# A change to a kernel

A Trainium2 kernel in raw Bass. Each change is traced through the code before it is run; then its result is given, and at the end why.

## The inputs

From the reference program:

~~~python
D_MODEL = 1024
BATCH = 1
SEQ = 256
DEPTH = 2
D_MIX = D_MODEL
HEAD_DIM = 64
A_HEADS = 6
A_DIM = A_HEADS * HEAD_DIM
IDX_HEADS = 4
IDX_DIM = 64
TOPK_MAX = 256
Q_BLOCK = 128
B_HEADS = 6
B_DK = 64
B_DV = 64
B_DIM = B_HEADS * B_DV
HGRN_CHUNK = 64
C_GROUPS = 4
C_DIM = D_MIX - A_DIM - B_DIM
C_GROUP_DIM = C_DIM // C_GROUPS
C_CHUNK = 128
ROPE_THETA = 10000.0
F_DENSE = 2816
N_EXPERTS = 8
TOP_K = 2
F_EXPERT = 3584
N_DENSE = (DEPTH + 1) // 2
N_MOE = DEPTH // 2
EPS = 1e-6
IN_WIDTHS = (A_DIM, HEAD_DIM, HEAD_DIM, IDX_HEADS * IDX_DIM, IDX_DIM, IDX_HEADS, B_HEADS * B_DK, B_HEADS * B_DK, B_HEADS * B_DV, B_HEADS * B_DV, 2 * C_DIM)
IN_DIM = sum(IN_WIDTHS)
N_HEADS = 16
HEAD_DIM_2 = D_MODEL // N_HEADS
HD = N_HEADS * HEAD_DIM_2
ROT_DIM = HEAD_DIM_2 // 4
ROPE_THETA_2 = 500000.0
N_KV_GROUPS = 2
HEADS_PER_GROUP = N_HEADS // N_KV_GROUPS
CMP_LEN = 32
CMP_STRIDE = 16
CMP_HIDDEN = 256
SLC_LEN = 64
SLC_TOPK = 16
WIN = 512
D_FF = 2816
CONV_W = 3
RMS_EPS = 1e-6
def setup_inputs(seed=0):
    out = dict(first_inputs(seed))
    for name, value in second_inputs(seed + 1).items():
        if name != "x":
            out[name + "_2"] = value
    return out
def setup_inputs(seed=0):
    import zlib
    import numpy as np
    out = dict(_drawn_inputs(seed))
    spreads = {}
    factors = {'hgrn_out_norm': 5.776,
     'gmlp_vnorm_g': 6.969,
     'gmlp_vnorm_b': 5.397,
     'gmlp_b_s': 8.0,
     'a_norm_2': 4.771,
     'a_b_f_2': 2.905,
     'a_q_gain_2': 8.0,
     'a_k_gain_2': 7.431,
     'kv_norm_2': 8.0,
     'kc_pe_2': 8.0,
     'vc_pe_2': 62.87,
     'kc_gain_2': 22.422,
     'ks_gain_2': 8.0,
     'kw_gain_2': 8.0,
     'b_norm_2': 8.0,
     'b_b_gate_2': 47.689,
     'b_q_gain_2': 8.0,
     'f_norm_2': 2.732,
     'f_conv_b_2': 5.722}
    for name, (base, spread) in spreads.items():
        noise = np.random.default_rng([zlib.crc32(name.encode()), seed]).standard_normal(out[name].shape)
        drawn = base * np.exp(spread * noise) if base else spread * noise
        out[name] = __import__('jax').numpy.asarray(drawn.astype(out[name].dtype))
    for name, factor in factors.items():
        out[name] = (out[name] * factor).astype(out[name].dtype)
    return out
~~~

## The kernel

This version passes the check below. Parts that the changes do not touch are left out, as marked.

~~~python
from contextlib import ExitStack, contextmanager
import numpy as np
import concourse.bass as bass
from concourse import mybir
F32 = mybir.dt.float32
F32R = mybir.dt.float32r
I32 = mybir.dt.int32
U32 = mybir.dt.uint32
ALU = mybir.AluOpType
ACT = mybir.ActivationFunctionType
AX = mybir.AxisListType
P = 128
D = 1024
KC = D // P
T = 256
TB = T // P
HD = 64
# ... lines 18 to 29 left out
FA_DIM = 3 * D + HEADS2
# ... lines 31 to 34 left out
FG = 512
NT = FG // P
DG = 256
RAW = 6
HI = 4
SLOT = 2048
LEVELS = 7
AQ, AK, AV, IQ, IK, IW, BQ, BF, BI, BG, CU = 0, 384, 448, 512, 768, 832, 836, 1220, 1604, 1988, 2372
C_ID = 0
# ... lines 44 to 85 left out
        self.parts, self.nth, self.first, self.last, self._at = [], [], [], [], []
# ... lines 87 to 113 left out
    def got(self, sem, k=1):
        self.waited[sem] = self.waited.get(sem, 0) + k
        return self._value(self.waited[sem], sem)
    def sent(self, sem, k=1):
        self.signalled[sem] = self.signalled.get(sem, 0) + k
        return self._value(self.signalled[sem], sem)
    @contextmanager
    def loop(self, n, rates):
        before = (dict(self.waited), dict(self.signalled))
# ... lines 123 to 131 left out
def build(nc, a, consts, out):
    with ExitStack() as ctx:
        def semaphore(name):
            return ctx.enter_context(nc.semaphore(name))
# ... lines 136 to 157 left out
        overflow_pass, main_pass = Routed("over"), Routed("main")
        raw_full = [semaphore(f"raw_full{r}") for r in range(RAW)]
# ... lines 160 to 168 stand in the diff
        conv_free = semaphore("conv_free")
        cmp_free = semaphore("cmp_free")
        w_used = semaphore("w_used")
# ... lines 172 to 188 left out
        act_hi = semaphore("act_hi")
# ... lines 190 to 197 stand in the diff
        lb_ln = semaphore("lb_ln")
# ... lines 199 to 225 left out
        lin_evac = semaphore("lin_evac")
        rows_ready = semaphore("rows_ready")
# ... lines 228 to 235 left out
        cond_cols = semaphore("cond_cols")
# ... lines 237 to 257 left out
        dve_step = semaphore("dve_step")
# ... lines 259 to 273 stand in the diff
        ld_ws = semaphore("ld_ws")
        def sb(name, shape, dt=F32):
            return ctx.enter_context(nc.sbuf_tensor(name, shape, dt))
        with nc.sbuf_tensor("raw", [P, RAW, SLOT], F32) as raw:
            pass
        w_lo = sb("w_lo", [P, RAW, SLOT], F32R)
# ... lines 280 to 286 stand in the diff
        X = sb("X", [P, TB, D])
        with nc.sbuf_tensor("Z", [P, TB * FA_DIM], F32) as Zf:
            pass
        Z_lo = sb("Z_lo", [P, TB * FA_DIM], F32R)
        with nc.sbuf_tensor("mix", [P, TB, D], F32) as mix:
# ... lines 292 to 296 left out
        with nc.sbuf_tensor("arena", [P, 11520], F32) as arena:
            pass
        arena_r = sb("arena_r", [P, 11520], F32R)
        ps = ctx.enter_context(nc.psum_tensor("ps", [P, 8, 512], F32))
        ident = const[:, C_ID:C_ID + P]
# ... lines 302 to 305 left out
        H = Zf[:, 2048:4096].rearrange("p (b n) -> p b n", b=TB)
        H_lo = Z_lo[:, 2048:4096].rearrange("p (b n) -> p b n", b=TB)
        gain = Zf[:, 4096:5120]
# ... lines 309 to 319 left out
        sm = Cut(small)
        sumsq = sm(2)
        rstd = sm(2)
# ... lines 323 to 347 left out
        iw_half = sm(8, b=2)
        fa_logf = sm(32, b=2)
# ... lines 350 to 355 stand in the diff
# ... lines 356 to 426 left out
# ... lines 427 to 433 stand in the diff
# ... lines 434 to 481 left out
        def rows(w, c0, nk, f0, nf):
            return w[c0 * P:(c0 + nk) * P, f0:f0 + nf].rearrange("(k p) f -> p k f", p=P)
        def linear_slots(w, n):
            got = []
            for f0 in range(0, n, FG):
                nf = min(FG, n - f0)
                nk = KC if nf <= FG // 2 else KC // 2
                got += [(nk, nf, rows(w, c, nk, f0, nf)) for c in range(0, KC, nk)]
            return got
        block = ctx.enter_context(nc.Block())
# ... lines 492 to 505 stand in the diff
            s["kv"] = linear_slots(a["kv_w_2"], KV_DIM)
# ... lines 507 to 509 left out
            s["nsa_in"] = linear_slots(a["b_w_in_2"][0], NSA_DIM)
            s["nsa_out"] = linear_slots(a["b_w_out_2"][0], D)
# ... lines 512 to 518 stand in the diff
# ... lines 519 to 521 left out
        def gate_slot(g):
            return max(0, 3 * g - 1)
        LEN, BASE = [], {}
        for name in ORDER:
# ... lines 526 to 530 left out
            else:
# ... lines 532 to 541 stand in the diff
            got, sent = counts.got, counts.sent
            n = 0
            def load(src, nk, nf):
                nonlocal n
                r = n % RAW
                if n >= RAW:
                    sp.wait_ge(w_used, n - RAW + 1)
                dst = raw[:, r, 0:nk * nf].rearrange("p (k f) -> p k f", k=nk)
                sp.dma_start(dst, src).then_inc(raw_full[r], 16)
                n += 1
            def dense(wg, wu, wd):
                def down(g):
                    load(rows(wd, 2 * g, 2, 0, D), 2, D)
                for g in range(N_GROUPS):
                    load(rows(wg, 0, KC, g * DG, DG), KC, DG)
                    load(rows(wu, 0, KC, g * DG, DG), KC, DG)
                    if g:
                        down(g - 1)
                down(N_GROUPS - 1)
# ... lines 561 to 605 left out
            sp.dma_start(out[0].rearrange("(b p) n -> p b n", p=P), X[:, :, :]).then_inc(stored, 16)
            sp.wait_ge(stored, 16)
        @block.gpsimd
        def _(pool):
            counts = Counts(pool)
            got, sent = counts.got, counts.sent
            def load(dst, src, sem, **how):
# ... lines 613 to 624 stand in the diff
            load(posi[:, 2:4], a["positions_2"][0].rearrange("(b p) -> p b", p=P), ld_late,
# ... lines 626 to 628 left out
            load(router, a["moe_w_router"][0].rearrange("(c p) e -> p c e", p=P), ld_first)
# ... lines 630 to 658 stand in the diff
                load(dst, a[name][0].partition_broadcast(P), ld_lp)
# ... lines 660 to 679 left out
        def _(act):
# ... lines 681 to 695 left out
            def upto(k):
                while n[0] <= min(k, stop[0] - 1):
                    split()
            def linear(name):
                upto(BASE[name] + len(SL[name]) - 1 + HI - 1)
# ... lines 701 to 745 left out
            def to_columns(first=0, bank=0):
                for k in range(first // 2, 4):
                    c = max(first, 2 * k)
                    act.wait_ge(tr_psum, got(tr_psum))
                    act.activation(xT_hi[:, c:2 * k + 2, :],
                                   ps[:, bank + k, :].rearrange("p (k t) -> p k t", k=2)[:, c - 2 * k:2, :],
                                   ACT.Copy).then_inc(xT_hi_ready, 1)
            def square_sums(src):
                for b in range(TB):
                    act.wait_ge(x_ready, got(x_ready))
                    act.activation(H[:, b, :], src[:, b, :], ACT.Square, accum_out=sumsq[:, b:b + 1]).then_inc(sumsq_ready, 1)
            def root(x, times=1):
                for _ in range(times):
                    act.wait_ge(root_in, got(root_in))
                    act.activation(x, x, ACT.Sqrt).then_inc(root_out, 1)
            def norm(bank=0):
                square_sums(X)
                root(rstd)
                to_columns(bank=bank)
# ... lines 765 to 811 left out
            def dense(name, conv):
                for g in range(N_GROUPS):
# ... lines 814 to 816 left out
                    if conv:
                        act.wait_ge(conv_done, got(conv_done))
                        gate = cgate[:, h:h + 512]
                    else:
# ... lines 821 to 826 stand in the diff
                        act.wait_ge(w_used, BASE[name] + gate_slot(g - 1) + 3)
# ... lines 828 to 835 stand in the diff
# ... lines 836 to 839 left out
            def second_sines():
                act.wait_ge(angles_ready, got(angles_ready))
                for s in (sin2, cos2):
# ... lines 843 to 878 stand in the diff
# ... lines 879 to 893 left out
                if l:
# ... lines 895 to 904 stand in the diff
# ... lines 905 to 911 left out
# ... lines 912 to 924 stand in the diff
                    act.activation(H_hi[:, :, :], H[:, :, :], ACT.Copy).then_inc(rows_high, 1)
# ... lines 926 to 947 left out
# ... lines 948 to 954 stand in the diff
                root(stat_a)
# ... lines 956 to 959 left out
            def conv_layer(name):
                act.wait_ge(conv_tr, got(conv_tr))
                act.activation(convT, ps[:, 7, 0:176], ACT.Copy).then_inc(conv_sb, 1)
# ... lines 963 to 1000 left out
        def _(pe):
# ... lines 1002 to 1010 left out
            def three(out_, lh, ll, rh, rl, start, stop):
# ... lines 1012 to 1018 stand in the diff
                while i < len(slots):
                    nk, nf, _ = slots[i]
                    per = KC // nk
                    if gi >= 2:
                        pe.wait_ge(lin_evac, got(lin_evac))
                    for part in range(per):
# ... lines 1025 to 1037 stand in the diff
                    if gi in between:
                        between[gi]()
# ... lines 1040 to 1062 stand in the diff
            due = []
            def columns(c):
# ... lines 1065 to 1071 stand in the diff
                    for k in range(first // 2, 4):
                        for c in range(max(first, 2 * k), 2 * k + 2):
                            last = pe.transpose(ps[:, bank + k, (c % 2) * T + b * P:(c % 2) * T + (b + 1) * P],
# ... lines 1075 to 1082 stand in the diff
                def transposed(i):
# ... lines 1084 to 1140 left out
                if rows_made is not None:
                    pe.wait_ge(lin_evac, rows_made)
                for k in range(n + 4):
# ... lines 1144 to 1146 left out
                        scores(k)
# ... lines 1148 to 1154 stand in the diff
                        for c in range(KC):
# ... lines 1156 to 1159 left out
                    last.then_inc(w_used, 1)
                def down(g):
# ... lines 1162 to 1171 left out
                    last.then_inc(w_used, 1)
# ... lines 1173 to 1178 stand in the diff
            def experts(to):
                def rows_slot(e, bank, part):
# ... lines 1181 to 1186 left out
                    last.then_inc(w_used, 1)
# ... lines 1188 to 1258 left out
            pe.wait_ge(ld_ident, 16)
            pe.wait_ge(cond_silu, got(cond_silu))
            pe.transpose(ps[:, 7, 0:KC], cond_rows, ident[0:KC, 0:KC]).then_inc(cond_tr, 1)
# ... lines 1262 to 1272 stand in the diff
                    for i, col in enumerate([AQ, AQ + P, AQ + 2 * P, None, IQ, IQ + P, None]):
                        for b in range(TB):
# ... lines 1275 to 1281 stand in the diff
                    for h in range(IDX_HEADS):
                        last = pe.matmul(ps[:, 4 + 2 * b + h % 2, (h // 2) * 256:(h // 2) * 256 + W],
                                         of_head(headsT, h)[:, 4 + h // 2, b * P:(b + 1) * P],
# ... lines 1285 to 1293 stand in the diff
                     [lambda c: z[:, c, AV:AV + HD]], None)
# ... lines 1295 to 1343 left out
                for h in range(B_HEADS):
                    v = [z[:, b, BI + h * HD:BI + (h + 1) * HD] for b in range(TB)]
                    A = [h_A[:, (h % 2 * 6 + h // 2 * TB + b) * P:][:, 0:P] for b in range(TB)]
                    pe.matmul(ps[:, 6, h * HD:(h + 1) * HD], A[0], v[0], start=True, stop=True)
# ... lines 1348 to 1354 stand in the diff
                pe.transpose(ps[:, 1, 0:4], bs_rows, ident[0:4, 0:4]).then_inc(ws_tr, 1)
# ... lines 1356 to 1362 left out
# ... lines 1363 to 1373 stand in the diff
                        for x in (xT_hi, xT_lo):
# ... lines 1375 to 1509 left out
        def _(dve):
# ... lines 1511 to 1523 left out
            def upto(k):
                while n[0] <= min(k, stop[0] - 1):
                    split()
            def step(ins):
                ins.then_inc(dve_step, 1)
                dve.wait_ge(dve_step, sent(dve_step))
            def tt(o, x, y, op):
                step(dve.tensor_tensor(o, x, y, op))
# ... lines 1532 to 1536 left out
            def stt(o, x, s, y, op0, op1):
                step(dve.scalar_tensor_tensor(o, x, s, y, op0, op1))
# ... lines 1539 to 1553 left out
            def to_columns(first=0, bank=0):
                for k in range(first // 2, 4):
                    c = max(first, 2 * k)
                    dve.wait_ge(xT_hi_ready, got(xT_hi_ready))
                    dve.tensor_tensor(xT_lo[:, c:2 * k + 2, :],
                                      ps[:, bank + k, :].rearrange("p (k t) -> p k t", k=2)[:, c - 2 * k:2, :],
                                      xT_hi[:, c:2 * k + 2, :].bitcast(F32), ALU.subtract).then_inc(xT_ready, 1)
# ... lines 1561 to 1568 left out
            def inv_rms():
                dve.wait_ge(sumsq_ready, got(sumsq_ready, 2))
                inv_root(rstd, sumsq, D)
            def gain_loaded():
                gains[0] += 16
                dve.wait_ge(ld_gain, gains[0])
            def scale_with_gain():
                gain_loaded()
                stt(mod[:, 1, :], mod[:, 1, :], 1.0, gain, ALU.add, ALU.mult)
            def norm_rows(adaptive):
                scale = mod[:, 1, :] if adaptive else gain
                for b in range(TB):
                    last = dve.scalar_tensor_tensor(H[:, b, :], X[:, b, :], rstd[:, b:b + 1], scale, ALU.mult, ALU.mult)
                    if adaptive:
                        step(last)
                        last = dve.tensor_tensor(H[:, b, :], H[:, b, :], mod[:, 0, :], ALU.add)
                    last.then_inc(rows_ready, 1)
                    dve.wait_ge(rows_ready, sent(rows_ready))
            def norm():
                inv_rms()
                gain_loaded()
                norm_rows(False)
                to_columns(bank=4)
# ... lines 1592 to 1595 left out
                def evac(gi, bank, f, nf):
                    step(dve.tensor_copy(z[:, 0, f:f + nf], ps[:, bank, 0:nf]))
                    dve.tensor_copy(z[:, 1, f:f + nf], ps[:, bank + 1, 0:nf]).then_inc(lin_evac, 1)
                    dve.wait_ge(lin_evac, sent(lin_evac))
                return evac
            def into_residual(gate):
                def evac(gi, bank, f, nf):
# ... lines 1603 to 1613 left out
# ... lines 1614 to 1657 stand in the diff
                step(dve.tensor_copy(posf[:, 0:2], posi[:, 0:2]))
                for b in range(TB):
                    angles(posf[:, b:b + 1], const[:, C_INV1:C_INV1 + 32], 32, sin1[:, b, :], cos1[:, b, :])
                beat().then_inc(angles_ready, 1)
# ... lines 1662 to 1672 left out
            def beat():
                return dve.tensor_copy(tick[:, 1:2], tick[:, 0:1])
# ... lines 1675 to 1747 left out
            def dense(name, conv):
                for g in range(N_GROUPS):
# ... lines 1750 to 1769 left out
                    else:
                        upto(k + 1 + 2)
# ... lines 1772 to 1785 stand in the diff
                iota = const[:, C_IOTA:C_IOTA + P]
                def product(k):
                    dve.wait_ge(w_used, k + 1)
# ... lines 1789 to 1856 left out
            def add_gated(of):
                for b in range(TB):
                    tt(acc[:, b, :].rearrange("p (k n) -> p k n", k=2), of(b),
                       mod[:, 2, :].rearrange("p (k n) -> p k n", k=2), ALU.mult)
# ... lines 1861 to 1873 stand in the diff
                z = zrows(IN_DIM)
# ... lines 1875 to 2003 left out
                dve.tensor_tensor(V, V, vn_b.unsqueeze(1).to_broadcast([P, TB, C_DIM]), ALU.add).then_inc(v_normed, 1)
                dve.wait_ge(v_normed, sent(v_normed))
                dve.wait_ge(ld_ws, 32 * (l + 1))
                dve.tensor_tensor(ws, ws, const[:, C_M01:C_M01 + P].unsqueeze(1).to_broadcast([P, 4, P]), ALU.mult).then_inc(ws_masked, 1)
                dve.wait_ge(ws_masked, sent(ws_masked))
# ... lines 2009 to 2016 stand in the diff
# ... lines 2017 to 2026 left out
                dve.tensor_tensor(mix[:, :, 2 * BD:D], g_t, z[:, :, CU:CU + C_DIM], ALU.mult).then_inc(rows_ready, 1)
                dve.wait_ge(rows_ready, sent(rows_ready))
                beat().then_inc(lp_free, 1)
                dve.wait_ge(lp_free, sent(lp_free))
                beat().then_inc(gain_free, 1)
                dve.wait_ge(gain_free, sent(gain_free))
# ... lines 2033 to 2057 stand in the diff
                    stop[0] = ROUTED + EARLY_LO
                    dve.wait_ge(rows_high, 1)
                    dve.tensor_tensor(H_lo[:, :, :], H[:, :, :], H_hi[:, :, :].bitcast(F32), ALU.subtract).then_inc(rows_low, 1)
# ... lines 2061 to 2100 left out
                    with dve.Else():
                        for sem, total, more in ((w_lo_ready, ROUTED + EARLY_LO - len(WHOLE), MOE_SLOTS), (dve_step, made, added)):
                            dve.wait_ge(sem, total)
                            dve.sem_inc(sem, more)
# ... lines 2105 to 2110 stand in the diff
            dve.wait_ge(ld_gain, gains[0])
# ... lines 2112 to 2115 left out
            beat().then_inc(gain_free, 1)
# ... lines 2117 to 2318 left out
~~~

## The check

Each version is built for the chip and then run in the instruction-level simulator with its race detector on. The run must end, and the outputs must be finite and agree with the reference within bounds. A version can fail by a data race, a semaphore race, a deadlock, NaN or inf, wrong values, a read of memory that it has not written, or a refusal by the build. The simulator fills memory that was never written with NaN and refuses most reads of bytes that still belong to an earlier tile.

## Change 1, to the kernel above

~~~diff
--- before.py
+++ after.py
@@ -160,9 +160,11 @@
         w_lo_ready = semaphore("w_lo_ready")
         result = semaphore("result")
         gain_free = semaphore("gain_free")
-        bias_taken = semaphore("bias_taken")
-        own_gate_taken = semaphore("own_gate_taken")
-        bias_free = semaphore("bias_free")
+        vec_rows = semaphore("vec_rows")
+        vec_wide = semaphore("vec_wide")
+        vec_made = semaphore("vec_made")
+        vec_clear = semaphore("vec_clear")
+        ld_bias = [semaphore(f"ld_bias{i}") for i in range(2)]
         lp_free = semaphore("lp_free")
         lb_free = semaphore("lb_free")
         ws_free = semaphore("ws_free")
@@ -190,8 +192,6 @@
         angles_ready = semaphore("angles_ready")
         sines = semaphore("sines")
         cond_silu = semaphore("cond_silu")
-        cond_ready = semaphore("cond_ready")
-        cond_hi = semaphore("cond_hi")
         lb_diff = semaphore("lb_diff")
         lb_exp = semaphore("lb_exp")
         lb_sum = semaphore("lb_sum")
@@ -259,15 +259,12 @@
         stored = semaphore("stored")
         ld_first = semaphore("ld_first")
         ld_late = semaphore("ld_late")
-        ada_sums = semaphore("ada_sums")
-        cond_wide_ready = semaphore("cond_wide_ready")
         ld_cond = semaphore("ld_cond")
         ld_ident = semaphore("ld_ident")
         ld_const = semaphore("ld_const")
         ld_conv = semaphore("ld_conv")
         ld_cmp = semaphore("ld_cmp")
         ld_gain = semaphore("ld_gain")
-        ld_mod = semaphore("ld_mod")
         ld_x = semaphore("ld_x")
         ld_lb = semaphore("ld_lb")
         ld_lp = semaphore("ld_lp")
@@ -280,7 +277,7 @@
         w_hi = sb("w_hi", [P, HI, SLOT], F32R)
         xT_hi = sb("xT_hi", [P, KC, T], F32R)
         xT_lo = sb("xT_lo", [P, KC, T], F32R)
-        with nc.sbuf_tensor("cond_wide", [P, KC, P], F32) as cond_wide, nc.sbuf_tensor("gate_sums", [P, D], F32) as gate_sums:
+        with nc.sbuf_tensor("vec", [P, 2, FG], F32) as vec:
             pass
         aT_hi = sb("aT_hi", [P, NT, T], F32R)
         aT_lo = sb("aT_lo", [P, NT, T], F32R)
@@ -350,6 +347,7 @@
         fa_c = sm(32, b=2)
         bsT = sm(4)
         condT = sm(8)
+        two_rows = sm(1)
         ar = Cut(arena)
         mod = ar(3 * D, m=3)
         a1 = ar.at
@@ -427,7 +425,6 @@
         zn = Zf[:, TB * KV_DIM:TB * (KV_DIM + NSA_DIM)].rearrange("p (b n) -> p b n", b=TB)
         gain_n = Zf[:, 5120:6144]
         logits_of = arena[0:N_EXPERTS, 7424:7424 + T]
-        bias_late = arena[:, 8448:8448 + 3 * D]
         blk_hl = [[x[:, 2 * i:2 * i + 2, :].rearrange("p a t -> p (a t)")[:, 0:480] for x in (aT_hi, aT_lo)]
                   for i in range(2)]
         def pairs_of(bank):
@@ -492,14 +489,10 @@
         def linears():
             s = {}
             for l in range(2):
-                for half in range(2):
-                    s[f"ada{l}{half}"] = linear_slots(a["w_ada"][l, :, half * 3 * D:(half + 1) * 3 * D], 3 * D)
+                for v in range(6):
+                    s[f"ada{l}{v}"] = [(2, D, rows(a["w_ada"][l], 2 * q, 2, v * D, D)) for q in range(KC // 2)]
                 s[f"in{l}"] = linear_slots(a["w_in"][l], IN_DIM)
                 s[f"out{l}"] = linear_slots(a["w_out"][l], D)
-                s[f"own{l}"] = s[f"ada{l}0"][8:]
-                s[f"ada{l}0"] = s[f"ada{l}0"][:8]
-                s[f"gate{l}"] = s[f"ada{l}1"][10:]
-                s[f"ada{l}1"] = s[f"ada{l}1"][:10]
             s["fa_in"] = linear_slots(a["a_w_in_2"][0], FA_DIM)
             s["fa_in"] = s["fa_in"][-1:] + s["fa_in"][:-1]
             s["fa_out"] = linear_slots(a["a_w_out_2"][0], D)
@@ -512,7 +505,8 @@
             return s
         SL = linears()
         N_GROUPS = F_DENSE // DG
-        ORDER = ["ada00", "own0", "in0", "ada01", "out0", "gate0", "ffn0", "ada10", "own1", "in1", "ada11", "out1", "gate1", "over", "moe",
+        ORDER = ["ada01", "ada00", "in0", "ada02", "ada04", "ada03", "ada05", "out0", "ada11", "ffn0", "ada10", "in1",
+                 "ada12", "ada14", "ada13", "ada15", "out1", "over", "moe",
                  "fa_in", "fa_out", "conv0", "kv", "nsa_in", "kc", "vc", "nsa_out", "conv1"]
         E_GROUPS = F_EXPERT // FG
         GROUPS = [(e, g) for e in range(N_EXPERTS) for g in range(E_GROUPS)]
@@ -532,10 +526,12 @@
                 LEN += [SLOT] * (3 * N_GROUPS)
         ROUTED = BASE["over"]
         EARLY, EARLY_HI, EARLY_LO = RAW, HI, 2
-        WHOLE = [BASE[name] + i for name in ("own0", "ada01", "gate0", "own1", "ada11", "gate1") for i in range(len(SL[name]))]
-        WHOLE_BANKS = [0, 1, 2, 3, 4, 7]
-        def whole_slot(l, i):
-            return BASE[f"ada{l}1"] + i if i < 10 else BASE[f"gate{l}"] + i - 10
+        VECTORS = [name for name in ORDER if name.startswith("ada")]
+        WHOLE = [BASE[name] + i for name in VECTORS for i in range(len(SL[name]))]
+        VEC_BANK = [0, 1, 0, 1, 0, 4, 5, 0, 0, 1, 0, 4]
+        WIDE_BANK = [4, 2, 2, 2, 2, 6, 4, 2, 2, 2, 2, 6]
+        def vec_used(i):
+            return BASE[VECTORS[i]] + len(SL[VECTORS[i]])
         @block.sync
         def _(sp):
             counts = Counts(sp)
@@ -613,12 +609,17 @@
                 pool.dma_start(dst, src, **how).then_inc(sem, 16)
             load(cond_rows, a["c"][0].rearrange("(k p) -> k p", p=P), ld_cond)
             load(ident, consts[:, C_ID:C_ID + P], ld_ident)
+            def bias_rows(i):
+                l, v = int(VECTORS[i][3]), int(VECTORS[i][4])
+                load(vec[32:P:64, i % 2, :], a["b_ada"][l, v * D:(v + 1) * D].rearrange("(s f) -> s f", s=2), ld_bias[i % 2])
+            pool.wait_ge(vec_clear, 1)
+            bias_rows(0)
+            bias_rows(1)
+            pool.wait_ge(raw_full[1], 16)
+            load(X[:, :, :], a["x"][0].rearrange("(b p) n -> p b n", p=P), ld_x)
             pool.wait_ge(raw_full[3], 16)
-            load(arena[:, 0:3 * D], a["b_ada"][0, 0:3 * D].partition_broadcast(P), ld_mod)
-            load(X[:, :, :], a["x"][0].rearrange("(b p) n -> p b n", p=P), ld_x)
+            load(gain, a["g_norm_mix"][0].partition_broadcast(P), ld_gain)
             pool.wait_ge(raw_full[1], 32)
-            load(gain, a["g_norm_mix"][0].partition_broadcast(P), ld_gain)
-            pool.wait_ge(raw_full[5], 32)
             load(const[:, P:C_END], consts[:, P:C_END], ld_const)
             load(posi[:, 0:2], a["positions"][0].rearrange("(b p) -> p b", p=P), ld_first,
                  allow_slow_non_contiguous=True)
@@ -630,29 +631,31 @@
             def gain_row(src):
                 pool.wait_ge(gain_free, got(gain_free))
                 load(gain, src.partition_broadcast(P), ld_gain)
-            def ada_bias(l, half):
-                if half == 0:
-                    pool.wait_ge(bias_taken, got(bias_taken))
-                else:
-                    pool.wait_ge(bias_free, got(bias_free))
-                load(bias_late, a["b_ada"][l, half * 3 * D:(half + 1) * 3 * D].partition_broadcast(P),
-                     ld_mod)
+            def next_bias(i):
+                pool.wait_ge(vec_wide, i - 1)
+                bias_rows(i)
             for l in range(2):
                 if l:
                     gain_row(a["g_norm_mix"][l])
-                    ada_bias(l, 0)
                     pool.wait_ge(lp_free, got(lp_free))
                 load(onorm, a["hgrn_out_norm"][l].partition_broadcast(P), ld_lp)
                 load(vn_g, a["gmlp_vnorm_g"][l].partition_broadcast(P), ld_lp)
                 load(vn_b, a["gmlp_vnorm_b"][l].partition_broadcast(P), ld_lp)
                 if l:
+                    pool.wait_ge(w_used, BASE["ffn0"] + 3 * N_GROUPS)
+                    pool.memset(vec[:, :, :], 0.0).then_inc(vec_clear, 1)
+                    pool.wait_ge(vec_clear, 2)
+                    next_bias(7)
                     pool.wait_ge(lb_free, got(lb_free))
                     load(lb_rows, a["hgrn_lb_logits"].partition_broadcast(P), ld_lb)
+                for i in range(6 * l + 2, 6 * l + 6):
+                    next_bias(i)
                 pool.wait_ge(ws_free, got(ws_free))
                 load(ws, a["gmlp_w_s"][l].rearrange("g t s -> t g s"), ld_ws)
                 load(bs_rows, a["gmlp_b_s"][l], ld_ws)
-                ada_bias(l, 1)
                 gain_row(a["g_norm_ffn"][l])
+                if l == 0:
+                    next_bias(6)
             gain_row(a["g_final"])
             pool.wait_ge(lp_free, got(lp_free))
             for dst, name in ((qg, "a_q_gain_2"), (kg, "a_k_gain_2"), (bf_b, "a_b_f_2")):
@@ -821,6 +824,8 @@
                         act.wait_ge(w_used, k + 1)
                         gate = ps[:, g % 2 * 2, :]
                     act.activation(act_g[:, h:h + 512], gate, ACT.Silu).then_inc(silu_done, 1)
+                    if name == "ffn0" and g == 0:
+                        vec_over_rows(6)
                     if name == "ffn0" and g == 4:
                         second_sines()
                     if g >= 2:
@@ -828,8 +833,6 @@
                     act.wait_ge(act_prod, got(act_prod))
                     act.activation(aT_hi[:, h // T:h // T + 2, :], act_f[:, h:h + 512].rearrange("p (j t) -> p j t", j=2),
                                    ACT.Copy).then_inc(act_hi, 1)
-                if name == "ffn0":
-                    cond_columns()
                 upto(BASE[name] + 3 * N_GROUPS - 1 + HI - 1)
             def rotary_sines():
                 act.wait_ge(angles_ready, got(angles_ready))
@@ -843,36 +846,34 @@
                     act.activation(s, s, ACT.Sin).then_inc(sines, 1)
                 for s in (sinc, cosc):
                     act.activation(s[0:N_CMP, :], s[0:N_CMP, :], ACT.Sin).then_inc(sines, 1)
-            def cond_columns():
-                act.wait_ge(cond_ready, got(cond_ready))
-                act.activation(xT_hi[:, 0:4, :].rearrange("p a (b m) -> p (a b) m", b=2),
-                                         condT.unsqueeze(2).to_broadcast([P, KC, P]), ACT.Copy).then_inc(cond_hi, 1)
-            def conditioned(name):
-                upto(BASE[name] + 4)
-                act.activation(cond_wide[:, :, :], condT.unsqueeze(2).to_broadcast([P, KC, P]),
-                               ACT.Copy).then_inc(cond_wide_ready, 1)
-                upto(BASE[name] + 6)
+            def vec_row(i):
+                act.wait_ge(w_used, vec_used(i))
+                act.wait_ge(ld_bias[i % 2], 16 * (i // 2 + 1))
+                for s in range(2):
+                    last = act.activation(vec[64 * s:64 * s + 32, i % 2, :], ps[64 * s:64 * s + 32, VEC_BANK[i], :], ACT.Copy)
+                last.then_inc(vec_rows, 1)
+            def vec_over_rows(i):
+                act.wait_ge(vec_wide, i + 1)
+                w = WIDE_BANK[i]
+                v = int(VECTORS[i][4]) % 3
+                act.activation(mod[:, v, :].rearrange("p (k n) -> p k n", k=2), ps[:, w:w + 2, :],
+                               ACT.Copy).then_inc(vec_made, 1)
+            def conditioned(l):
+                if l == 0:
+                    act.wait_ge(vec_clear, 1)
+                    vec_row(0)
                 square_sums(X)
-                upto(BASE[name] + 7)
                 root(rstd)
-                linear(name)
-                upto(BASE["in" + name[3]])
+                vec_row(6 * l + 1)
+                upto(BASE[f"in{l}"])
                 to_columns(bank=4)
-            def whole_sums(l, groups):
-                for g in groups:
-                    act.wait_ge(w_used, whole_slot(l, 2 * g + 1) + 1)
-                    dst = gate_sums[:, 512 * g - 2048:512 * g - 1536] if g >= 4 else arena[:, 512 * g:512 * g + 512]
-                    act.activation(dst, ps[:, WHOLE_BANKS[g], :], ACT.Copy).then_inc(ada_sums, 1)
             def log_of_sigmoid(t):
                 act.wait_ge(lf_abs, got(lf_abs))
                 act.activation(t, t, ACT.Exp, scale=-1.0).then_inc(lf_exp, 1)
                 act.wait_ge(lf_exp, sent(lf_exp))
                 act.activation(t, t, ACT.Ln, bias=ones[:, 0:1]).then_inc(lf_ln, 1)
             for l in range(2):
-                if l == 0:
-                    upto(0)
-                    cond_columns()
-                conditioned(f"ada{l}0")
+                conditioned(l)
                 z = zrows(IN_DIM)
                 base = BASE[f"in{l}"]
                 upto(base + 5)
@@ -895,10 +896,16 @@
                     log_of_sigmoid(h_t1)
                 copy_heads(headsT.rearrange("p n t -> p (n t)"), [(4, 512), (5, 512), (6, 512), (7, 256)], P)
                 act.wait_ge(w_used, base + len(SL[f"in{l}"]))
-                act.wait_ge(lin_evac, 10 + 12 * l)
+                act.wait_ge(lin_evac, 6 + 8 * l)
                 act.activation(z[:, :, BG:BG + BD], z[:, :, BG:BG + BD], ACT.Silu).then_inc(gate_silu, 1)
                 act.activation(z[:, :, CU:CU + 2 * C_DIM], z[:, :, CU:CU + 2 * C_DIM], ACT.Gelu).then_inc(gelu_uv, 1)
-                whole_sums(l, range(4))
+                first = 6 * l + 2
+                vec_row(first)
+                vec_row(first + 1)
+                vec_over_rows(first)
+                vec_row(first + 2)
+                vec_over_rows(first + 1)
+                vec_over_rows(first + 2)
                 attend(dsa[l], att_bufs, att_T, dsa_places)
                 act.wait_ge(rec_tr, got(rec_tr))
                 act.activation(h_QK, ps[:, 5:8, :].rearrange("p k n -> p (k n)"), ACT.Copy).then_inc(rec_cols, 1)
@@ -912,13 +919,18 @@
                 act.activation(wsT.rearrange("p g n -> p (g n)"), ps[:, 0, :], ACT.Copy).then_inc(ws_sb, 1)
                 act.activation(bsT, ps[:, 1, 0:4], ACT.Copy).then_inc(ws_sb, 1)
                 root(stat_a[:, 0:12])
-                whole_sums(l, [4])
+                vec_row(6 * l + 5)
                 upto(BASE[f"out{l}"] + 1)
                 to_columns(3, bank=4)
                 linear(f"out{l}")
-                norm()
-                whole_sums(l, [5])
+                square_sums(X)
+                root(rstd)
+                vec_over_rows(6 * l + 5)
                 if l == 0:
+                    upto(BASE["ffn0"])
+                to_columns()
+                if l == 0:
+                    vec_row(6)
                     dense("ffn0", False)
                 else:
                     stop[0] = ROUTED + EARLY_HI
@@ -948,7 +960,7 @@
             log_of_sigmoid(stat_b)
             for i in range(2):
                 upto(BASE["fa_in"] + 8 + 4 * i)
-                act.wait_ge(lin_evac, 24 + 3 + 2 * i)
+                act.wait_ge(lin_evac, 16 + 3 + 2 * i)
                 x = zrows(FA_DIM)[:, :, i * D:(i + 1) * D]
                 act.activation(head_sq, x, ACT.Square).then_inc(head_squares, 1)
                 upto(BASE["fa_in"] + 10 + 2 * i)
@@ -1012,7 +1024,7 @@
                 pe.matmul(out_, lh, rh, start=start, stop=False)
                 pe.matmul(out_, lh, rl, start=False, stop=False)
                 return pe.matmul(out_, ll, rh, start=False, stop=stop)
-            def linear(name, blocks=TB, cond=False, between={}):
+            def linear(name, blocks=TB, between={}):
                 f = gi = 0
                 slots = SL[name]
                 i = 0
@@ -1025,13 +1037,9 @@
                         hi, lo = slot(nk)
                         for k in range(nk):
                             c = part * nk + k
-                            if not cond:
-                                columns(c)
+                            columns(c)
                             for b in range(blocks):
-                                if cond:
-                                    xh, xl = (x[:, c // 2, c % 2 * P:c % 2 * P + P] for x in (xT_hi, xT_lo))
-                                else:
-                                    xh, xl = (x[:, c, b * P:(b + 1) * P] for x in (xT_hi, xT_lo))
+                                xh, xl = (x[:, c, b * P:(b + 1) * P] for x in (xT_hi, xT_lo))
                                 last = three(ps[:, 2 * (gi % 2) + b, 0:nf], xh, xl, hi[:, k, :], lo[:, k, :],
                                              c == 0, c == KC - 1)
                         last.then_inc(w_used, 1)
@@ -1040,23 +1048,27 @@
                     i += per
                     gi += 1
                 got(lin_evac, min(2, gi))
-            def whole(l, slots):
-                for i in slots:
-                    assert n[0] == whole_slot(l, i)
-                    whole_part(i, WHOLE_BANKS[i // 2])
-            def own_gate(l, slots):
-                for i in slots:
-                    assert n[0] == BASE[f"own{l}"] + i
-                    whole_part(i, 3 - i // 2)
-            def whole_part(i, bank):
+            def vector(i):
+                out_ = ps[:, VEC_BANK[i], :]
+                for q in range(KC // 2):
                     k = n[0]
+                    assert k == BASE[VECTORS[i]] + q
                     pe.wait_ge(raw_full[k % RAW], 16 * (k // RAW + 1))
                     n[0] += 1
-                    for c in range(4):
-                        last = pe.matmul(ps[:, bank, :], cond_wide[:, i % 2 * 4 + c, :],
-                                         raw[:, k % RAW, c * FG:(c + 1) * FG], start=i % 2 == 0 and c == 0,
-                                         stop=i % 2 == 1 and c == 3)
+                    w = raw[:, k % RAW, :].rearrange("p (c s f) -> p c s f", c=2, s=2)
+                    for c in range(2):
+                        for s in range(2):
+                            last = pe.matmul(out_[HD * s:HD * s + HD, :],
+                                             condT[:, 2 * q + c:2 * q + c + 1].to_broadcast([P, HD]), w[:, c, s, :],
+                                             start=q == 0 and c == 0, stop=q == KC // 2 - 1 and c == 1)
                     last.then_inc(w_used, 1)
+            def over_rows(i):
+                pe.wait_ge(vec_rows, i + 1)
+                for s in range(2):
+                    rows_ = slice(HD * s, HD * s + HD)
+                    last = pe.matmul(ps[:, WIDE_BANK[i] + s, :], two_rows[rows_, :].to_broadcast([HD, P]),
+                                     vec[rows_, i % 2, :], start=True, stop=True)
+                last.then_inc(vec_wide, 1)
             def turns(n_, bank):
                 for _ in range(n_):
                     pe.matmul(ps[:, bank, :], ident, const[:, 0:FG], start=True, stop=True)
@@ -1065,7 +1077,7 @@
                 while due and due[0] <= c // 2:
                     pe.wait_ge(xT_ready, got(xT_ready))
                     due.pop(0)
-            def to_columns(src, first=0, bank=0, blocks=True, beside=None):
+            def to_columns(src, first=0, bank=0, blocks=True):
                 for b in range(TB):
                     if b == 0 or blocks:
                         pe.wait_ge(rows_ready, got(rows_ready))
@@ -1075,8 +1087,6 @@
                                                 src[:, b, c * P:(c + 1) * P], ident)
                         if b == TB - 1:
                             last.then_inc(tr_psum, 1)
-                if beside:
-                    beside()
                 assert not due
                 due.extend(range(first // 2, 4))
             def attend(at, bufs, Ts, ops, rows_made=None):
@@ -1148,7 +1158,7 @@
                     if 0 <= k - 4 < n and at.parts[k - 4][0] != "heads":
                         sums(k - 4)
                 pe.wait_ge(att_taken, at.outs(n - 1))
-            def dense():
+            def dense(first=None):
                 def hidden(g, m):
                     hi, lo = slot(KC)
                     for j in range(2):
@@ -1173,6 +1183,8 @@
                 for g in range(N_GROUPS):
                     for m in range(2):
                         hidden(g, m)
+                    if g == 0 and first:
+                        first()
                     if g:
                         down(g - 1)
                 down(N_GROUPS - 1)
@@ -1262,11 +1274,13 @@
             for _ in range(8):
                 pe.matmul(ps[:, 6, 0:P], ident, ident, start=True, stop=True)
             for l in range(2):
-                pe.wait_ge(cond_cols, got(cond_cols))
-                linear(f"ada{l}0", 1, True)
-                pe.wait_ge(cond_wide_ready, l + 1)
-                own_gate(l, range(0, 2))
-                to_columns(H, bank=4, beside=lambda: own_gate(l, range(2, 4)))
+                if l == 0:
+                    pe.wait_ge(cond_cols, got(cond_cols))
+                    vector(0)
+                    over_rows(0)
+                vector(6 * l + 1)
+                over_rows(6 * l + 1)
+                to_columns(H, bank=4)
                 z = zrows(IN_DIM)
                 def head_columns():
                     pe.wait_ge(heads_ready, got(heads_ready))
@@ -1275,7 +1289,7 @@
                             x = k_twice[:, i // 4, b].rearrange("p s d -> p (s d)") if col is None else z[:, b, col:col + P]
                             last = pe.transpose(ps[:, 4 + i // 2, (i % 2) * T + b * P:(i % 2) * T + (b + 1) * P], x, ident)
                     last.then_inc(heads_tr, 1)
-                linear(f"in{l}", between={0: lambda: pe.wait_ge(own_gate_taken, 2 * l + 2), 4: head_columns})
+                linear(f"in{l}", between={4: head_columns})
                 pe.wait_ge(heads_sb, got(heads_sb, 4))
                 for b in range(TB):
                     W = (b + 1) * P
@@ -1285,9 +1299,17 @@
                                          of_head(headsT, h)[:, 6, 0:W], start=True, stop=True)
                     last.then_inc(idx_scores, 1)
                 pe.wait_ge(lin_evac, got(lin_evac, 0))
-                whole(l, range(0, 8))
+                first = 6 * l + 2
+                vector(first)
+                vector(first + 1)
+                over_rows(first)
+                vector(first + 2)
+                pe.wait_ge(vec_made, 5 * l + 1)
+                over_rows(first + 1)
+                pe.wait_ge(vec_made, 5 * l + 2)
+                over_rows(first + 2)
                 pe.wait_ge(idx_taken, got(idx_taken))
-                pe.wait_ge(ada_sums, got(ada_sums, 4))
+                pe.wait_ge(vec_made, 5 * l + 3)
                 attend(dsa[l], att_bufs, att_T, [
                     (lambda h, b=b, hb=hb: of_head(headsT, h)[:, 2 * hb + h // 2, b * P:(b + 1) * P],
                      lambda h, b=b: of_head(headsT, h)[:, 3, 0:(b + 1) * P],
@@ -1348,7 +1370,7 @@
                     pe.matmul(ps[:, 7, h * HD:(h + 1) * HD], h_AX[:, (h % 2 * 3 + h // 2) * P:][:, 0:P], v[0], start=True, stop=False)
                     last = pe.matmul(ps[:, 7, h * HD:(h + 1) * HD], A[1], v[1], start=False, stop=True)
                 last.then_inc(o_out, 1)
-                whole(l, range(8, 10))
+                vector(6 * l + 5)
                 pe.wait_ge(ws_masked, got(ws_masked))
                 for g in range(C_GROUPS):
                     pe.transpose(ps[:, 0, g * P:(g + 1) * P], ws[:, g, :], ident)
@@ -1363,11 +1385,12 @@
                 last.then_inc(spatial, 1)
                 to_columns(mix, 3, bank=4, blocks=False)
                 linear(f"out{l}")
-                whole(l, range(10, 12))
-                got(ada_sums, 2)
+                if l == 0:
+                    vector(6)
+                over_rows(6 * l + 5)
                 to_columns(H)
                 if l == 0:
-                    dense()
+                    dense(lambda: over_rows(6))
                 else:
                     for c in range(KC):
                         columns(c)
@@ -1614,44 +1637,27 @@
                     beat().then_inc(lin_evac, 1)
                     dve.wait_ge(lin_evac, sent(lin_evac))
                 return evac
-            mods = [0]
-            def condition():
-                beat().then_inc(cond_ready, 1)
-                dve.wait_ge(cond_ready, sent(cond_ready))
-                upto(0)
-                dve.wait_ge(cond_hi, got(cond_hi))
-                cb = condT.unsqueeze(2).to_broadcast([P, KC, P])
-                dve.tensor_tensor(xT_lo[:, 0:4, :].rearrange("p a (b m) -> p (a b) m", b=2), cb, xT_hi[:, 0:4, :].rearrange("p a (b m) -> p (a b) m", b=2).bitcast(F32), ALU.subtract).then_inc(cond_cols, 1)
-                dve.wait_ge(cond_cols, sent(cond_cols))
-            def ada(name):
-                flat = arena[:, 0:3 * D]
-                bias = flat if name == "ada00" else bias_late
-                def evac(gi, bank, f, nf):
-                    if gi == 0:
-                        mods[0] += 16
-                        dve.wait_ge(ld_mod, mods[0])
-                    dve.tensor_tensor(flat[:, f:f + nf], bias[:, f:f + nf], ps[:, bank, 0:nf], ALU.add).then_inc(lin_evac, 1)
-                    dve.wait_ge(lin_evac, sent(lin_evac))
-                def rows_in_memory():
+            def normed_for_mixers(l):
+                if l == 0:
                     dve.wait_ge(ld_x, 16)
                     beat().then_inc(x_ready, 2)
                     dve.wait_ge(x_ready, sent(x_ready, 2))
-                def rows_of_norm():
-                    scale_with_gain()
-                    norm_rows(True)
-                between = {2: inv_rms, 3: rows_of_norm}
-                if name == "ada00":
-                    between[1] = rows_in_memory
-                linear(name, evac, between, 0)
-                l = int(name[3])
+                inv_rms()
+                if l == 0:
+                    gain_loaded()
+                    dve.wait_ge(vec_wide, 1)
+                    two = [x.rearrange("p (k n) -> p k n", k=2) for x in (mod[:, 1, :], gain)]
+                    stt(two[0], ps[:, WIDE_BANK[0]:WIDE_BANK[0] + 2, :], 1.0, two[1], ALU.add, ALU.mult)
+                shift = WIDE_BANK[6 * l + 1]
+                for b in range(TB):
+                    stt(H[:, b, :], X[:, b, :], rstd[:, b:b + 1], mod[:, 1, :], ALU.mult, ALU.mult)
+                    h = H[:, b, :].rearrange("p (k n) -> p k n", k=2)
+                    if b == 0:
+                        dve.wait_ge(vec_wide, 6 * l + 2)
+                    dve.tensor_tensor(h, h, ps[:, shift:shift + 2, :], ALU.add).then_inc(rows_ready, 1)
+                    dve.wait_ge(rows_ready, sent(rows_ready))
                 upto(BASE[f"in{l}"])
                 to_columns(bank=4)
-                upto(BASE[f"in{l}"] + 1)
-                for i in range(2):
-                    dve.wait_ge(w_used, BASE[f"own{l}"] + 2 * i + 2)
-                    f = 2 * D + 512 * i
-                    dve.tensor_tensor(flat[:, f:f + 512], bias[:, f:f + 512], ps[:, 3 - i, :], ALU.add).then_inc(own_gate_taken, 1)
-                dve.wait_ge(own_gate_taken, 2 * l + 2)
             def first_angles():
                 dve.wait_ge(ld_const, 16)
                 dve.wait_ge(ld_first, 32)
@@ -1772,14 +1778,14 @@
                         dve.wait_ge(w_used, k + 2)
                     if name == "ffn0" and g == 3:
                         second_angles()
+                    if name == "ffn0" and g == 5:
+                        dve.wait_ge(vec_made, 5)
+                        scale_with_gain()
                     dve.wait_ge(silu_done, got(silu_done))
                     dve.tensor_tensor(act_f[:, cols], act_g[:, cols], up, ALU.mult).then_inc(act_prod, 1)
                     dve.wait_ge(act_hi, got(act_hi))
                     dve.tensor_tensor(aT_lo[:, h // T:h // T + 2, :], act_f[:, cols].rearrange("p (j t) -> p j t", j=2),
                                       aT_hi[:, h // T:h // T + 2, :].bitcast(F32), ALU.subtract).then_inc(act_ready, 1)
-                if name == "ffn0":
-                    dve.wait_ge(w_used, BASE[name] + gate_slot(N_GROUPS - 1) + 2)
-                    condition()
                 upto(BASE[name] + 3 * N_GROUPS - 1 + 2)
                 dve.wait_ge(w_used, BASE[name] + 3 * N_GROUPS)
             def experts(to, base):
@@ -1861,13 +1867,14 @@
                     dve.tensor_tensor(X[:, b, :], X[:, b, :], acc[:, b, :], ALU.add).then_inc(x_ready, 1)
                     dve.wait_ge(x_ready, sent(x_ready))
             step(dve.memset(tick, 0.0))
+            dve.memset(vec[:, :, :], 0.0).then_inc(vec_clear, 1)
+            dve.wait_ge(ld_ident, 16)
+            step(dve.tensor_reduce(two_rows, ident[:, 0:P:32], AX.X, ALU.add))
             dve.wait_ge(cond_tr, got(cond_tr))
-            step(dve.tensor_copy(condT, ps[:, 7, 0:KC]))
+            dve.tensor_copy(condT, ps[:, 7, 0:KC]).then_inc(cond_cols, 1)
             lp_loads = 0
             for l in range(2):
-                if l == 0:
-                    condition()
-                ada(f"ada{l}0")
+                normed_for_mixers(l)
                 if l:
                     beat().then_inc(lb_free, 1)
                     dve.wait_ge(lb_free, sent(lb_free))
@@ -2009,8 +2016,6 @@
                 dve.wait_ge(o_out, got(o_out))
                 for b in range(TB):
                     step(dve.tensor_copy(h_O[:, b, :], ps[:, 6 + b, 0:BD]))
-                beat().then_inc(bias_free, 1)
-                dve.wait_ge(bias_free, sent(bias_free))
                 tt(h_sq, h_O, h_O, ALU.mult)
                 step(dve.tensor_reduce(stat_a[:, 0:12], h_sq.rearrange("p b (h d) -> p (b h) d", d=HD), AX.X, ALU.add))
                 inv_root(stat_a[:, 0:12], stat_a[:, 0:12], HD)
@@ -2033,25 +2038,19 @@
                 upto(BASE[f"out{l}"])
                 to_columns(3, bank=4)
                 def shift_and_scale():
-                    mods[0] += 16
-                    dve.wait_ge(ld_mod, mods[0])
-                    dve.wait_ge(ada_sums, 6 * l + 4)
-                    tt(arena[:, 0:2 * D], arena[:, 0:2 * D], bias_late[:, 0:2 * D], ALU.add)
                     scale_with_gain()
                     if l:
                         step(dve.memset(acc, 0.0))
+                dve.wait_ge(vec_made, 5 * l + 3)
                 linear(f"out{l}", into_residual(True), {0: shift_and_scale})
-                if l == 0:
-                    upto(BASE["ffn0"])
                 inv_rms()
                 norm_rows(True)
                 gain_taken()
+                if l == 0:
+                    upto(BASE["ffn0"])
                 to_columns()
                 if l == 0:
                     upto(BASE["ffn0"] + 1)
-                dve.wait_ge(ada_sums, 6 * l + 6)
-                dve.tensor_tensor(mod[:, 2, :], gate_sums[:, :], bias_late[:, 2 * D:3 * D], ALU.add).then_inc(bias_taken, 1)
-                dve.wait_ge(bias_taken, sent(bias_taken))
                 if l == 0:
                     dense("ffn0", False)
                 else:
@@ -2105,6 +2104,7 @@
                             dve.wait_ge(sem, total + more)
                     stop[0] = len(LEN)
                     experts(main_pass, BASE["moe"])
+                dve.wait_ge(vec_made, 5 * l + 4)
                 add_gated(sums if l == 0 else lambda b: acc[:, b, :].rearrange("p (k n) -> p k n", k=2))
             inv_rms()
             gains[0] += 16
~~~

### Trace

1. The hunks, in order.
- Semaphores: five are removed; `vec_rows`, `vec_wide`, `vec_made`, `vec_clear` and `ld_bias[0..1]` are added.
- `cond_ready`, `cond_hi`, `ada_sums`, `cond_wide_ready` and `ld_mod` are removed.
- `vec` [128,2,512] fp32 replaces `cond_wide` and `gate_sums`. `two_rows` is added and `bias_late` is removed.
- `linears`: twelve vectors of 4 slots, each 2×1024 = `SLOT`. New `ORDER`, `WHOLE`, `VEC_BANK`, `WIDE_BANK`.
- Pool: `bias_rows`, `next_bias`, a memset of `vec`, moved loads.
- ScalarE: `vec_row`, `vec_over_rows`, `lin_evac` waits of 6+8l and 16+3+2i.
- TensorE: `vector`, `over_rows`, `dense(first)`.
- VectorE: `normed_for_mixers`, `scale_with_gain` at g=5, waits on `vec_made`, the first memset, `two_rows`.

2. Values. `VECTORS` 0..11 are ada01, 00, 02, 04, 03, 05, 11, 10, 12, 14, 13, 15.
- A slot holds weight rows 2q and 2q+1, viewed `(c s f)` and multiplied by `condT` column 2q+c. Half s lands on partitions 64s..64s+63.
- Do the two `start` matmuls in one bank clear each other? The Trainium skill, "PSUM — Partial Sum Buffer", says the clear covers only the quadrants written. s=0 writes quadrants 0–1 and s=1 writes 2–3, so the groups are independent.
- `two_rows` sums `ident` columns 0, 32, 64, 96, so it is 1 on those partitions. `over_rows` adds row 64s (product) and row 64s+32 (bias from `vec[32:P:64]`). Rows 33..63 and 97..127 are zeros from the memset.
- Its two row tiles go to banks w and w+1, never one bank.
- `v % 3` sends i=2, 3, 4, 5 to gate, scale, shift, gate.

3. Aliasing. `vec` is 4096 bytes and is freed at once, so `aT_hi` (4×256×4 = 4096) covers it. Does ffn0 overwrite vector 6 before `over_rows(6)` reads it?
- The first `aT_hi` write follows `vec_over_rows(6)`, whose `act.wait_ge(vec_wide, 7)` holds the queue until that matmul is complete.
- In layer 1 the pool memset waits for `w_used` ≥ BASE["ffn0"]+33, the last `down`. `vec_clear` 2 then precedes `next_bias(7)`.
- `vec_row(7)` waits for `ld_bias[1]` 64, so it follows the memset. All of `vec` is rewritten under its own name before `over_rows(7)`.

4. Ring of two halves. `vec_row(i)` overwrites what `over_rows(i-2)` read. It waits for `ld_bias[i%2]` ≥ 16(i//2+1), and that DMA is issued after `vec_wide` ≥ i−1. For i=2: 32 and 1. For i=7: 64 and 6. For i=11: 96 and 10. For i=0 and 1, ScalarE and the pool both wait for `vec_clear` 1. One DMA per semaphore is in flight at a time.

5. Counts.
- `vec_made`: i=2, 3, 4 give 1, 2, 3; i=5 gives 4; i=6 gives 5; i=8, 9, 10 give 6, 7, 8; i=11 gives 9. The waits 5l+1, 5l+2, 5l+3, 5l+4 and 5 match.
- `lin_evac`: 2884 columns make 6 groups and out makes 2, so 8 per layer instead of 12. That gives 6+8l and a base of 16.
- `ld_gain`: 16 in `normed_for_mixers(0)`, 32 at out0, 48 at g=5, 64 at out1, in the order of the pool's loads.
- `cond_cols` has one increment and one wait. It comes after the `step` on `two_rows`, so it covers that write too.

6. PSUM at a layer's start.
- Banks 4–5 (i=0) are read by a stepped `stt` before `rows_ready`, which gates the transposes into 4–7.
- Banks 2–3 are read by the instruction that increments `rows_ready`. Both increments are awaited before `in{l}` reuses them.
- Banks 0 and 1 are released by `vec_rows`, awaited in `over_rows`.
- In layer 1, `vector(7)` (bank 0) and `over_rows(7)` (banks 2–3) follow `down(10)`. The removed `ada10` linear wrote banks 0–3 at that point. The waits inside `down` are left out.

7. PSUM mid-layer.
- `vector(2)` and `vector(3)` follow the `lin_evac` wait. `vector(4)` reuses bank 0 after `vec_rows` 3.
- Each reuse of banks 2–3 waits for `vec_made`, and so does `attend`.
- The ScalarE order row2, row3, over2, row4, over3, over4 fits this. Row4's bias needs `vec_wide` 3, which needs only `vec_rows` 3, so no cycle forms.

8. PSUM late in the layer.
- `vector(5)` takes bank 4 at the point of the old `whole(l, range(8, 10))`, and its reader sits where `whole_sums(l, [4])` stood.
- `vector(6)` (bank 5) and `over_rows(5)` (banks 6–7) follow out0, whose `columns` waited for `xT_ready` on banks 5–7.
- `over_rows(6)` writes banks 4–5 after `vec_rows` 7, the read of bank 5.
- The banks of `down` are left out. Its operand `aT_hi` is produced on ScalarE behind `vec_over_rows(6)`, and no wait on `vec_made` stands there.

9. `mod` hazards.
- The i=3 write to `mod[1]` comes after `rows_ready`, through TensorE and `vec_wide`. The i=6 write follows `norm_rows` by the same chain.
- The i=5 write to `mod[2]` follows `square_sums` and `root`, which wait for `x_ready` and `root_in` from VectorE after out0.
- The i=8 write follows `add_gated`, whose `x_ready` gates layer 1.

10. Pool progress.
- `raw_full[1]` 32 is slot 7. It needs `w_used` 2, which needs `cond_cols` and the loads of slots 0 and 1.
- `next_bias(7)` precedes the `lb_free` wait, which depends on `vec_wide` 8, so the order is the safe one.
- `next_bias(6)` follows `gain_free`, raised before out0, and is needed only after out0.
- The added `upto(BASE["ffn0"])` replaces the look-ahead that now ends inside ada11. The body of `split` and the SP loop are left out.

11. Legality.
- Each VectorE op has at most one PSUM input, and the pool touches only SBUF.
- The bias DMA steps partitions in dim 0, which is where the Trainium skill, "DMA: Bandwidth & Descriptors", says the partition comes from.
- On a step-0 stationary operand (`to_broadcast([P, HD])`) the Trainium skill does not say. This stays open.
- The size of `small` is left out.

12. One increment for two activations. `vec_row` increments only on its second activation. ScalarE queues are strict FIFO, but completion order is stated only for matmuls. The s=0 copy is therefore covered only if the later increment counts for the earlier instruction. Step 8 leans on the same order. This is a possible race, not a certain one.

13. Weighing. No printed line gives a fault that is certain. The counts, banks and aliasing all close. The riskiest new access is the read of `vec` over `aT_hi` in layer 1, closed by `pool.memset(vec[:, :, :], 0.0)` behind the `w_used` wait and `pool.wait_ge(vec_clear, 2)`. What remains possible is a refusal of the broadcast operand, which would be met first, and then the single increment of step 12. The forecast is a pass.

Verdict before the run: it passes the check (chance of passing: 70 in 100).

### Result

The version passed the check. It also gave the right result on a Trainium2 chip.

## Why change 1 passed

A near version read memory that it had not written, or went out of bounds:

~~~text
RuntimeError: Attempt to read data for sbuf tensor vec (id: 11) accessed memory that's potentially conflicting with
  - aT_hi (line 273, 
~~~

From that version to this one:

~~~diff
--- before.py
+++ after.py
@@ -644,4 +644,6 @@
                 if l:
                     pool.wait_ge(w_used, BASE["ffn0"] + 3 * N_GROUPS)
+                    pool.memset(vec[:, :, :], 0.0).then_inc(vec_clear, 1)
+                    pool.wait_ge(vec_clear, 2)
                     next_bias(7)
                     pool.wait_ge(lb_free, got(lb_free))
~~~

The weakest place is the aliasing of `vec`. It is freed at once, so `aT_hi`, also 4096 bytes per partition, lies over it, and `dense("ffn0")` writes `aT_hi` before layer 1 uses `vec` again.

`over_rows(7)` reads `vec[rows_, i % 2, :]` on partitions 0–63 and 64–127. `vec_row(7)` writes only 0–31 and 64–95, and `bias_rows(7)` only 32 and 96. Partitions 33–63 and 97–127 are written as `vec` only by a memset.

The deciding rule is the simulator's, shown by the message: most reads of bytes that still belong to another tile are refused, and this one was. The near version lacks `pool.memset(vec[:, :, :], 0.0)`, and its message names `vec` against `aT_hi`. The reader is not named; it is likely `over_rows(7)`. In layer 0, `dve.memset(vec[:, :, :], 0.0)` protects the same read.

In this version the memset follows `w_used` ≥ `BASE["ffn0"] + 3 * N_GROUPS`, the last `down`. `pool.wait_ge(vec_clear, 2)` then holds `next_bias(7)`. `vec_row(7)` waits for `ld_bias[1]` 64 and `over_rows(7)` for `vec_rows` 8, so both follow the memset.

The stale rows meet zeros of `two_rows`, so finite leftovers would likely add nothing on a chip (not run).

The trace in hindsight. Step 3 decided it, with the right cause.

- Step 1, "five are removed": the first hunk removes three semaphores, the diff eight in all.
- Step 2, "weight rows 2q and 2q+1": `rows(a["w_ada"][l], 2 * q, 2, v * D, D)` takes the blocks 2q and 2q+1 of 128 rows each, not two single rows.
- Step 6, "`ada10` linear wrote banks 0–3": with `blocks` 1 it wrote banks 0 and 2; `own_gate` wrote 3 and 2.

Steps 6, 8, 10 and 11 rested on left-out lines: `down`, `split`, the SP loop and the size of `small`.

The result settles step 11: the broadcast operand builds and was right on the chip. The single increment of step 12 is in the passing version and the detector accepted it; one chip run does not establish a completion order.

To carry over. When a freed scratch tensor shares bytes with a later tensor and is used again after that tensor is written, list the partitions that each reader covers. Check that all of them, zero-weighted ones included, are rewritten under the scratch name, after the other tensor's last reader.
